# A change to a kernel

A Trainium2 kernel in raw Bass. Each change is traced through the code before it is run; then its result is given, and at the end why.

## The inputs

From the reference program:

~~~python
D_MODEL = 2048
BATCH = 1
SEQ = 512
DEPTH = 1
HEAD_DIM = 64
DIFF_HEADS = D_MODEL // 4 // (2 * HEAD_DIM)
FOX_HEADS = D_MODEL // 4 // HEAD_DIM
NSA_HEADS = D_MODEL // 2 // HEAD_DIM
NSA_GROUPS = 4
NSA_HPG = NSA_HEADS // NSA_GROUPS
CMP_BLOCK = 32
CMP_STRIDE = 16
CMP_HIDDEN = 256
SEL_BLOCK = 64
SEL_TOPK = 16
WINDOW = 512
QBLK = 128
NUM_BUCKETS = 32
MAX_DISTANCE = 128
N_GROUPS = 8
EXPERTS_PER_GROUP = 8
N_EXPERTS = N_GROUPS * EXPERTS_PER_GROUP
TOP_K_EXPERTS = 2
D_EXPERT = D_MODEL // 8
MOE_CHUNK = 128
RMS_EPS = 1e-6
NEG_INF = -1e30
SEL_FORCE = 1e4
D_IN = sum(SPLIT_SIZES)
D_MIX = DIFF_HEADS * 2 * HEAD_DIM + FOX_HEADS * HEAD_DIM + NSA_HEADS * HEAD_DIM
kernel_name = "hybrid_diff_fox_nsa_hmoe"
_drawn_inputs = setup_inputs
def setup_inputs(seed: int = 0) -> dict:
    key = jax.random.key(seed)
    ks = jax.random.split(key, 24)
    def nrm(k, shape, scale):
        return jax.random.normal(k, shape, jnp.float32) * scale
    return {
        "x": nrm(ks[0], (BATCH, SEQ, D_MODEL), 1.0),
        "ln1": 1.0 + nrm(ks[1], (DEPTH, D_MODEL), 0.02),
        "w_in": nrm(ks[2], (DEPTH, D_MODEL, D_IN), D_MODEL ** -0.5),
        "diff_lambda": nrm(ks[3], (DEPTH, 4, HEAD_DIM), 0.1),
        "diff_subln": 1.0 + nrm(ks[4], (DEPTH, 2 * HEAD_DIM), 0.02),
        "fox_bf": 1.0 + 3.0 * jax.random.uniform(ks[5], (DEPTH, FOX_HEADS), jnp.float32),
        "cmp_pos_k": nrm(ks[6], (DEPTH, CMP_BLOCK, HEAD_DIM), 0.1),
        "cmp_w1_k": nrm(ks[7], (DEPTH, CMP_BLOCK * HEAD_DIM, CMP_HIDDEN), (CMP_BLOCK * HEAD_DIM) ** -0.5),
        "cmp_w2_k": nrm(ks[8], (DEPTH, CMP_HIDDEN, HEAD_DIM), CMP_HIDDEN ** -0.5),
        "cmp_pos_v": nrm(ks[9], (DEPTH, CMP_BLOCK, HEAD_DIM), 0.1),
        "cmp_w1_v": nrm(ks[10], (DEPTH, CMP_BLOCK * HEAD_DIM, CMP_HIDDEN), (CMP_BLOCK * HEAD_DIM) ** -0.5),
        "cmp_w2_v": nrm(ks[11], (DEPTH, CMP_HIDDEN, HEAD_DIM), CMP_HIDDEN ** -0.5),
        "t5_table": nrm(ks[12], (NUM_BUCKETS, DIFF_HEADS + NSA_HEADS), 0.5),
        "w_out": nrm(ks[13], (DEPTH, D_MIX, D_MODEL), D_MIX ** -0.5),
        "ln2": 1.0 + nrm(ks[14], (DEPTH, D_MODEL), 0.02),
        "router_group_w": nrm(ks[15], (DEPTH, D_MODEL, N_GROUPS), D_MODEL ** -0.5),
        "router_group_b": nrm(ks[16], (DEPTH, N_GROUPS), 0.01),
        "router_expert_w": nrm(ks[17], (DEPTH, D_MODEL, N_EXPERTS), D_MODEL ** -0.5),
        "router_expert_b": nrm(ks[18], (DEPTH, N_EXPERTS), 0.01),
        "w_gate": nrm(ks[19], (DEPTH, N_EXPERTS, D_MODEL, D_EXPERT), D_MODEL ** -0.5),
        "w_up": nrm(ks[20], (DEPTH, N_EXPERTS, D_MODEL, D_EXPERT), D_MODEL ** -0.5),
        "w_down": nrm(ks[21], (DEPTH, N_EXPERTS, D_EXPERT, D_MODEL), D_EXPERT ** -0.5),
        "ln_f": 1.0 + nrm(ks[22], (D_MODEL,), 0.02),
    }
def setup_inputs(seed=0):
    import zlib
    import numpy as np
    out = dict(_drawn_inputs(seed))
    spreads = {}
    factors = {'diff_lambda': 8.0,
     'diff_subln': 13.616,
     'cmp_pos_k': 42.181,
     'router_group_b': 16.552,
     'router_expert_b': 27.818,
     'ln_f': 7.974,
     'cmp_w1_k': 2.998,
     'cmp_w2_k': 2.75,
     'cmp_pos_v': 4.65,
     'ln2': 5.193}
    for name, (base, spread) in spreads.items():
        noise = np.random.default_rng([zlib.crc32(name.encode()), seed]).standard_normal(out[name].shape)
        drawn = base * np.exp(spread * noise) if base else spread * noise
        out[name] = __import__('jax').numpy.asarray(drawn.astype(out[name].dtype))
    for name, factor in factors.items():
        out[name] = (out[name] * factor).astype(out[name].dtype)
    return out
~~~

## The kernel

This version passes the check below. Parts that the changes do not touch are left out, as marked.

~~~python
import math
from contextlib import ExitStack
import numpy as np
import concourse.bass as bass
from concourse import mybir
F32 = mybir.dt.float32
F32R = mybir.dt.float32r
BF16 = mybir.dt.bfloat16
I32 = mybir.dt.int32
U32 = mybir.dt.uint32
ALU = mybir.AluOpType
ACT = mybir.ActivationFunctionType
AX_X = mybir.AxisListType.X
P = 128
D = 2048
T = 512
NT = T // P
KT = D // P
HD = 64
# ... lines 20 to 33 left out
N_GROUPS = 8
PER_GROUP = 8
E_ALL = N_GROUPS * PER_GROUP
D_EXPERT = D // 8
# ... lines 38 to 47 left out
CAP = 64
C_IDENT = 0
C_TRI = C_IDENT + P
# ... lines 51 to 56 left out
C_IOTA = C_DIAG + P
# ... lines 58 to 67 left out
STEPS = {"diff": DIFF_STEPS, "fox": FOX_STEPS, "nsa": NSA_STEPS}
UNITS = 4
assert DIFF_HEADS == UNITS and FOX_HEADS == 2 * UNITS and GROUPS == UNITS
HEADS = [(kind, u) for kind in ("diff", "fox", "nsa") for u in range(UNITS)]
ALL = [(g, kind, HEADS[g][1], pr, qb) for g in range(len(HEADS)) for kind, pr, qb in STEPS[HEADS[g][0]]]
START = [[step[0] for step in ALL].index(g) for g in range(len(HEADS))] + [len(ALL)]
FOX0, NSA0 = START[UNITS], START[2 * UNITS]
LOOK = 3
# ... lines 76 to 92 left out
COLUMNS = column_tiles()
# ... lines 94 to 100 left out
def stagings(n, on_act):
    g, name, _ = COLUMNS[n]
# ... lines 103 to 112 left out
def fillings():
    out = [([], []) for _ in range(len(ALL))]
    for g in range(len(HEADS) - 1):
        lo, hi = max(START[g] - LOOK, 0), START[g + 1] - LOOK
        slots = [(n, half) for n in range(lo, hi) for half in range(2 if len(STEPS[HEADS[g][0]]) == NT else 1)]
# ... lines 118 to 125 left out
        slots = slots[:-1]
        tiles = range(FIRST[g + 1], FIRST[g + 2])
        turns = sum(COLUMNS[i][1] == "v" for i in tiles)
        places, at = len(slots) - turns, 0
        for j, i in enumerate(tiles):
            parts = (j + 1) * places // len(tiles) - j * places // len(tiles)
            assert parts > 0
            for a in range(parts):
                n, half = slots[at]
                out[n][half].append((i, a * KT // parts, (a + 1) * KT // parts, False))
                at += 1
            if COLUMNS[i][1] == "v":
                n, half = slots[at]
                out[n][half].append((i, KT, KT, True))
                at += 1
        assert at == len(slots)
# ... lines 142 to 149 left out
def split_parts():
    places = [(n, half) for n in range(len(ALL)) for half in range(2)]
    begins, ends = {}, {}
    for z, (n, half) in enumerate(places):
        for tile, lo, hi, turns in FILL[n][half]:
            if lo == 0:
                begins[tile] = z
            if lo < hi == KT or turns:
                ends[tile] = z
    out = {place: [] for place in places}
    for i in range(SPLIT_V, ALL_TILES):
        window = [z for z in range(ends[i - 2] + (2 if COLUMNS[i - 2][1] == "k" else 1), begins[i]) if places[z][0] < NSA0 or places[z][1] == 1]
        window = window[:-1] if len(window) > 3 else window
        for part in range(4):
            out[places[window[part * len(window) // 4]]].append((i, part))
# ... lines 165 to 168 left out
for a in range(NT + 1):
    for part in range(4):
        step = OUT_FIRST - LOOK * 2 + part if a == 0 else OUT_FIRST + NT * (a - 1) + min(part, 2)
        SPLITS[step, 1].append((ALL_TILES + a, part))
PASSES = T // CAP
PER = PER_GROUP
SLOTS = 6
CHUNKS = 3 * E_ALL
ONCE = (SLOTS,)
# ... lines 178 to 183 stand in the diff
assert 2 * CAP == P and CHUNKS % SLOTS == 0 and PER % 2 == 0
LOAD_ORDER = [(0, 0), (0, 1)] + [load for e in range(1, E_ALL - 2) for load in ((e, 0), (e, 1), (e - 1, 2))]
LOAD_ORDER += [(E_ALL - 3, 2)] + [(e, kind) for e in range(E_ALL - 2, E_ALL) for kind in range(3)]
# ... lines 187 to 192 left out
def signals_of(n):
    return 4 if any(n in pair for pair in QUARTERED) else 1
# ... lines 195 to 201 left out
def constants():
# ... lines 203 to 223 left out
    c[:, C_CANY:C_DIAG] = valid.any(-1).T
    c[:, C_DIAG:C_IOTA] = np.where(p[None, :] <= p[:, None], 0.0, NEG)
    rank = 8 * (p // 64) + p // 4 % 8 + 16 * (p % 4 + 4 * (p // 32 % 2))
    c[:, C_IOTA:C_RANK] = np.arange(CAP)
# ... lines 228 to 233 left out
        self.eng, self.sem, self.base, self.reg, self.per, self.local = eng, sem, 0, None, 0, 0
# ... lines 235 to 250 left out
        self.eng, self.sem = eng, sem
# ... lines 252 to 254 left out
def bcast(ap, axis, n):
    dims = [list(x) for x in ap.ap]
    return bass.AP(ap.tensor, ap.offset, dims[:axis] + [[0, n]] + dims[axis:])
# ... lines 258 to 261 left out
def hybrid_block_moe_kernel(nc, x_in, ln1, w_in, diff_lambda, diff_subln, fox_bf, cmp_pos_k, cmp_w1_k,
# ... lines 263 to 265 left out
    with ExitStack() as ctx:
# ... lines 267 to 270 left out
        def sem(name):
            return ctx.enter_context(nc.semaphore(name))
# ... lines 273 to 275 left out
        KB = 256
        X0, HT0, MIX0, RING0, AT0, END = 0, 32 * KB, 64 * KB, 96 * KB, 128 * KB, 188 * KB
        arena, rounded = {}, {}
        for name, a, b in (("x", X0, HT0), ("ht", HT0, MIX0), ("mix", MIX0, RING0), ("ring", RING0, AT0), ("at", AT0, END)):
            place = -(-nc.sbuf_base // 32) * 32
# ... lines 281 to 320 left out
        xT = region(HT0, 2, KT, HALF)
        xg = [region(MIX0 + 8 * KB * b, D) for b in range(2)]
# ... lines 323 to 325 left out
        pick = region(RING0 + 28 * KB, PER * CAP)
# ... lines 327 to 336 left out
        iota = consts[:, C_IOTA:C_IOTA + E_ALL]
# ... lines 338 to 340 left out
        slot_of_row = consts[:, C_TRI + 3 * P:C_TRI + 3 * P + E_ALL]
# ... lines 342 to 346 left out
        at = [0]
# ... lines 348 to 379 left out
        ln2_sb = tiny(KT)
# ... lines 381 to 387 left out
        row_rstd = tiny(N_GROUPS)
        group_slots = tiny(PER)
        own_weight = [tiny(1) for _ in range(2)]
# ... lines 391 to 405 left out
        slot_hot = region(AT0 + 2 * KB, 2, NT, CAP)
# ... lines 407 to 418 left out
        banks = psum("banks", [P, 8, T])
        S = banks[:, 0:4, :].rearrange("p (a b) t -> p a b t", a=2)
        PT = banks[:, 4:6, :]
        O = banks[:, 6, :].rearrange("p (a b c) -> p a b c", a=2, b=2)
# ... lines 423 to 430 stand in the diff
        def ends_all(c, g, e8):
            return isinstance(c, int) and isinstance(g, int) and (g, e8) == (N_GROUPS - 1, PER - 1)
        def in_pieces(c, g, e8):
            return isinstance(c, int) and isinstance(g, int) and g == N_GROUPS - 1 and e8 >= PER - 2
# ... lines 435 to 443 stand in the diff
        lam_tmp = sb("lam_tmp", [P, 2, HD])
        g_tmp = sb("g_tmp", [P, 6, NT, N_GROUPS])
        r_tmp = sb("r_tmp", [P, 12, NT])
# ... lines 447 to 490 left out
        group_ready, cums_ready, row_hot_ready, rows_ready2, idx_ready = (
            sem("group_ready"), sem("cums_ready"), sem("row_hot_ready"), sem("rows_ready2"), sem("idx_ready"))
        chosen_ready, ranks_ready, most_ready = sem("chosen_ready"), sem("ranks_ready"), sem("most_ready")
# ... lines 494 to 499 stand in the diff
        ex_in = [sem(f"ex_in{s}") for s in range(FAST_SLOTS)]
        piece_in = [[sem(f"piece_in{e}_{k}") for k in range(4)] for e in (E_ALL - 2, E_ALL - 1)]
        tail_in = [sem(f"tail_in{m}") for m in range(2)]
# ... lines 503 to 534 left out
        def _(sp):
# ... lines 536 to 550 left out
            def load(n):
                if n >= RING:
                    sp.wait_ge(projected, n - RING + 1)
                at = 0
# ... lines 555 to 605 left out
            def load_quarters(pair):
                for k in range(4):
                    part = slice(k * KT // 4 * D_EXPERT, (k + 1) * KT // 4 * D_EXPERT)
                    for n in pair:
# ... lines 610 to 616 left out
                        sp.dma_start(chunk[s][:, part], sources[kind][:, e, part]).then_inc(ex_in[s], 16)
# ... lines 618 to 652 left out
            sp.wait_ge(xg_in[0], 16)
# ... lines 654 to 667 left out
            def load_pieces(pair):
                for k in range(4):
                    part = slice(k * KT // 4 * D_EXPERT, (k + 1) * KT // 4 * D_EXPERT)
                    for n in pair:
# ... lines 672 to 674 left out
                        sp.dma_start(chunk[slot_of(n)][:, part], sources[kind][:, e, part]).then_inc(piece_in[e - E_ALL + 2][k], 16)
# ... lines 676 to 708 left out
        def _(pool):
# ... lines 710 to 720 left out
            def gather(c, g, i, b):
                pool.wait_ge(idx_ready, c + 1)
                pool.wait_ge(out_landed, 16 * (c * N_GROUPS + g - 1) if not isinstance(g, int) or g > 0 else 16 * N_GROUPS * c)
                fence(c, g)
                if begins_all(c, g):
                    pool.indirect_dma_start(
                        xg[b], None, x2_dram, bass.IndirectOffsetOnAxis(ap=idx_i[:, 0:1].bitcast(U32), axis=0),
                        bounds_check=T - 1, oob_is_err=False).then_inc(xg_in[b], 16)
                nc.gpsimd.tensor_copy(g_idx[b][:], idx_i[:, bass.ds(g, 1)]).then_inc(g_copied, 1)
                if begins_all(c, g):
                    pool.wait_ge(xg_in[b], 16)
# ... lines 732 to 734 left out
                pool.indirect_dma_start(
                    xg[b], None, x2_dram, bass.IndirectOffsetOnAxis(ap=g_idx[b][:].bitcast(U32), axis=0),
                    bounds_check=T - 1, oob_is_err=False).then_inc(xg_in[b], 16)
# ... lines 738 to 763 left out
        def _(pe):
            mm = nc.tensor.matmul
# ... lines 766 to 812 left out
            def turn(n, width=P):
# ... lines 814 to 866 left out
            def scores(n):
# ... lines 868 to 874 left out
                for half in range(2):
                    rows = slice(half * HD, (half + 1) * HD)
# ... lines 877 to 885 left out
                if kind == "both":
                    W = (qb + 1) * P
                    for win in range(2):
                        for half in range(2):
                            rows = slice(half * HD, (half + 1) * HD)
# ... lines 891 to 907 left out
            def values(n):
# ... lines 909 to 922 left out
                else:
# ... lines 924 to 926 left out
                    for j, (part, kb) in enumerate(blocks):
                        for half in range(2):
                            rows = slice(half * HD, (half + 1) * HD)
# ... lines 930 to 1025 left out
            def add_logits(t):
                pe.wait_ge(x2_copied, 4 * t + 4)
                for k in range(KT):
                    ins = mm(PJ[:, t * R:(t + 1) * R], hT[:, k, t * P:(t + 1) * P], rw_sb[:, k, :],
# ... lines 1030 to 1037 left out
            def place_rows(c):
                pe.wait_ge(row_hot_ready, c + 1)
                fence(c)
                for t in range(NT):
                    ins = mm(acc[:, 2, 0:2 * N_GROUPS], row_hot[:, t, :], placed[:, t, :], start=t == 0, stop=t == NT - 1)
                ins.then_inc(rows_ready2, 1)
            def place_slots(c):
                pe.wait_ge(slots1_ready, c + 1)
                fence(c)
                for t in range(NT):
                    ins = mm(acc[:, 0, 0:E_ALL], row_hot[:, t, :], slots1[:, t, :], start=t == 0, stop=t == NT - 1)
                ins.then_inc(slots_ready, 1)
            def place_marks(c):
                pe.wait_ge(marks_ready, c + 1)
                fence(c)
                for j in range(2 * NT):
                    for side in range(2):
                        ins = mm(acc[side * CAP:(side + 1) * CAP, 1, 0:2 * E_ALL], slot_hot[:, j // NT, j % NT, :],
                                 marks[:, j // NT, j % NT, :], start=j == 0, stop=j == 2 * NT - 1)
                ins.then_inc(spread_ready, 1)
            def keep_busy(n):
                for k in range(n):
                    mm(Oflat[:, 0:P], hT[:, k % (KT // 2), 0:P], ident, start=True, stop=True)
            keep_busy(8)
            pe.wait_ge(group_ready, 1)
            for t in range(NT):
                for i in range(t + 1):
                    ins = mm(acc[:, 3, t * N_GROUPS:(t + 1) * N_GROUPS], before_b[:] if i == t else ones_b[:],
                             group_hot[:, i, :], start=i == 0, stop=i == t)
            for i in range(NT):
                ins = mm(acc[:, 3, NT * N_GROUPS:(NT + 1) * N_GROUPS], ones_b[:], group_hot[:, i, :],
                         start=i == 0, stop=i == NT - 1)
# ... lines 1070 to 1076 stand in the diff
                    ins = mm(PT[:, 1, t * E_ALL:(t + 1) * E_ALL], before_b[:] if i == t else ones_b[:],
                             chosen[:, i, :], start=i == 0, stop=i == t)
            for i in range(NT):
                ins = mm(PT[:, 0, 0:E_ALL], ones_b[:], chosen[:, i, :], start=i == 0, stop=i == NT - 1)
            ins.then_inc(ranks_ready, 1)
# ... lines 1082 to 1105 stand in the diff
                pe.wait_ge(pick_ready, done + 1)
                if first:
                    pe.wait_ge(idx_ready, c + 1)
                pe.wait_ge(xg_in[b], (c * (N_GROUPS // 2) + i) * 16 + 16)
                rows = xg[b].rearrange("r (p k) -> r k p", k=KT)
                for j in range(KT):
# ... lines 1112 to 1115 left out
                    at = last_user(TURN4, j)
                    if at is not None:
                        pe.wait_ge(xT_v if at % 2 else xT_a, copies_ahead(c, g) + (at // 2 + 1))
                    fence(c, g)
                    mm(place[TURN4[j]], rows[:, j, :], pick, start=True, stop=True).then_inc(picked, 1)
            def chunk_landed(c, g, e8, kind):
                slot = (3 * e8 + kind) % SLOTS
                before = (c - 1) * (CHUNKS // SLOTS) + g * (3 * PER // SLOTS) + (SLOT_LOADS[slot] + (3 * e8 + kind) // SLOTS)
                if isinstance(c, int):
                    n = LOAD_PLACE[g * PER + e8, kind]
                    if n in ONCE:
                        pe.wait_ge(once_in, 32)
                        return [part[:, k * D_EXPERT:(k + 1) * D_EXPERT] for part in second_gate for k in range(KT // 2)]
# ... lines 1129 to 1134 left out
            def spread_result(c, g, e8):
# ... lines 1136 to 1139 left out
                for m in range(2):
                    pe.wait_ge(y_v, e * 2 + (m + 1))
                    fence(c, g)
                    for part in (y_high, y_low):
                        for side in range(2):
                            rows = slice(side * CAP, (side + 1) * CAP)
                            ins = mm(acc[:, 2 * m + side, :], spread[e8 % 2][rows, :], part[rows, m, :],
                                     start=e8 == 0 and part is y_high, stop=e8 == PER - 1 and part is y_low)
                    if m == 0 and e8 == PER - 1:
                        ins.then_inc(first_spread, 1)
                ins.then_inc(spread_done, 1)
            def gate_up(c, g, e8):
                gate = chunk_landed(c, g, e8, 0)
# ... lines 1153 to 1163 stand in the diff
                if e8 == 0:
                    for i in range(PER):
                        mm(place[0:CAP, RSTD + i * N_GROUPS:RSTD + (i + 1) * N_GROUPS], pick[:, i * CAP:(i + 1) * CAP], row_rstd,
                           start=True, stop=True)
                for j in range(KT):
                    if picks is not None:
                        pe.wait_ge(xT_v if j % 2 else xT_a, done + j // 2 + 1)
                    if j % 4 == 0 and in_pieces(c, g, e8):
                        pe.wait_ge(piece_in[e8 - PER + 2][j // 4], 32)
                    x = xT[:, 0 if fast(c) else e8 // 4, j, e8 % 4 * CAP:(e8 % 4 + 1) * CAP]
                    mm(place[0:CAP, 0:D_EXPERT], x, gate[j], start=j == 0, stop=j == KT - 1)
                    ins = mm(place[CAP:2 * CAP, 0:D_EXPERT], x, up[j], start=j == 0, stop=j == KT - 1)
                    if begins_all(c, g) and e8 < len(QUARTERED) and j % 4 == 3 and j < KT - 1:
                        ins.then_inc(quarter_used, 1)
                ins.then_inc(gu_done, 1)
            def turn_hidden(c, g, e8):
                pe.wait_ge(hid_done, c * E_ALL + g * PER + e8 + 1)
                fence(c, g)
                for j in range(2):
                    ins = nc.tensor.transpose(gu_bank[e8 % 2][:, D_EXPERT + j * CAP:D_EXPERT + (j + 1) * CAP],
                                              hid[0:CAP, j:D_EXPERT:2], ident[0:CAP, 0:CAP])
                ins.then_inc(hid_transposed, 1)
            def down_product(c, g, e8):
# ... lines 1187 to 1191 left out
                for m in range(2):
                    if ends_all(c, g, e8):
                        pe.wait_ge(tail_in[m], 16)
                    for j in range(2):
                        for side in range(2):
                            ins = mm(PT[side * CAP:(side + 1) * CAP, m, :], hidT[:, j, :],
# ... lines 1198 to 1210 left out
            def group(c, g, i, b, begins, final):
                for e8 in range(PER):
                    if in_pieces(c, g, e8):
                        finish_expert(c, g, e8 - 1, begins)
                        gate_up(c, g, e8)
# ... lines 1216 to 1221 stand in the diff
                    elif not begins:
                        finish_expert(c, g - 1, PER - 1, False)
                    if e8 == PER // 2 - 1 and fast(c):
                        pick_half(g, 1)
                if final:
                    finish_expert(c, g, PER - 1, begins)
                    spread_result(c, g, PER - 1)
                elif fast(c):
# ... lines 1230 to 1236 stand in the diff
            most = pe.value_load(most_i[0:1, 0:1], min_val=0, max_val=T)
            with pe.If(most > CAP):
                with pe.Fori(1, PASSES + 1) as c:
# ... lines 1240 to 1253 left out
        def _(act):
# ... lines 1255 to 1259 left out
            def round_tile(n):
# ... lines 1261 to 1264 left out
                fn(w_high[n % 2][:, :, 0:width], ring[n % RING][:, :, 0:width], ACT.Copy).then_inc(w_rounded, 1)
# ... lines 1266 to 1268 left out
            def round_rows(t):
                for j in range(4):
                    g = 4 * t + j
                    act.wait_ge(hT_transposed, g + 1)
                    fn(hT_high[:, 4 * j:4 * j + 4, t * P:(t + 1) * P],
                       S[:, g // 2 % 2, g % 2, :].rearrange("p (a b) -> p a b", a=4), ACT.Copy).then_inc(hT_rounded, 1)
# ... lines 1275 to 1291 left out
            def take_out(n):
                g, name, _ = COLUMNS[n]
                if name == "misc":
                    act.wait_ge(projected, n + 1)
                    fn(turning[0:MISC, :], PJ[0:MISC, :], ACT.Copy).then_inc(staged_a, 1)
# ... lines 1297 to 1301 left out
                if name == "v":
                    fn(turning, PJ[:], ACT.Copy).then_inc(staged_a, 1)
# ... lines 1304 to 1312 left out
            def take_turned(n):
# ... lines 1314 to 1317 left out
                fn(v_live[g % 3].rearrange("p t n -> p (t n)"), PJ[:], ACT.Copy).then_inc(staged_a, 1)
# ... lines 1319 to 1323 left out
            fn(strip_sb[0:T5_HEADS, :], Oflat[0:T5_HEADS, 0:STRIP], ACT.Copy, scale=-1.0).then_inc(strip_copied, 1)
# ... lines 1325 to 1332 left out
            fn(fg[:].rearrange("p t n -> p (t n)"), PJ[:, 0:NT * MISC], ACT.Copy).then_inc(staged_a, 1)
            act.wait_ge(staged_a, 2)
            fn(gates, fg[:, :, FOX_HEADS:], ACT.Exp, scale=-1.0).then_inc(g_exp, 1)
# ... lines 1336 to 1339 left out
            fn(fz[:, 1], fz[:, 1], ACT.Exp, scale=-1.0).then_inc(f_exp, 1)
# ... lines 1341 to 1351 left out
            fn(negc_sb[0:FOX_HEADS, :], PT[0:FOX_HEADS, 1, :], ACT.Copy, scale=-1.0).then_inc(cum_copied_a, 1)
            act.wait_ge(gelu_in, 1)
            fn(gl_a, gl_a, ACT.Tanh, scale=math.sqrt(2 / math.pi)).then_inc(gelu_tanh, 1)
# ... lines 1355 to 1378 left out
            def copy_pT(n):
# ... lines 1380 to 1384 left out
                fn(cmp_pT if kind == "cmp" else pT[:, 0, 0:w], PT[:, 0, 0:w], ACT.Copy).then_inc(pT_copied_a, 1)
# ... lines 1386 to 1415 left out
            def round_mix(c, t):
                act.wait_ge(out_done, OUTS[START[4 * c] if c < 3 else ALL_STEPS])
                cols = slice(t * P, (t + 1) * P)
                fn(mixT_high_r[:, 4 * c:4 * c + 4, cols], mixT[:, 4 * c:4 * c + 4, cols], ACT.Copy).then_inc(mix_high, 1)
# ... lines 1420 to 1449 left out
            for u, bank in enumerate((PT[:, 0, :], PT[:, 1, :], PJ[:], Oflat)):
                act.wait_ge(diff_turned, u + 1)
                fn(mixT_high_r[:, u, :], bank, ACT.Copy).then_inc(diff_high, 1)
# ... lines 1453 to 1455 left out
            def turn_copy(g):
                t, j = divmod(g, 4)
                act.wait_ge(x2_transposed, g + 1)
                fn(hT[:, 4 * j:4 * j + 4, t * P:(t + 1) * P], turn_banks[j].rearrange("p (a b) -> p a b", a=4), ACT.Copy)\
# ... lines 1460 to 1480 left out
            def copy_picked(c, g, first):
                place = first_banks if first else whole_banks
                for j in range(0, KT, 2):
                    act.wait_ge(picked, picks_ahead(c, g) + (j + 1))
# ... lines 1485 to 1494 stand in the diff
                    act.wait_ge(acc_added, done * NT + (n + 1))
                    if not fast(c) or done or n:
                        act.wait_ge(acc_squared, done * NT + n)
                    fn(acc[:, q, :], xg[b][:, q * T:(q + 1) * T], ACT.Square, accum_out=ss4[:, q:q + 1]).then_inc(acc_squared, 1)
                act.wait_ge(f_ms, done + 1)
                fn(fms, fms, ACT.Sqrt).then_inc(f_root, 1)
            def gate(c, g, e8):
                e = c * E_ALL + g * PER + e8
                place = gu_bank[e8 % 2]
                act.wait_ge(gu_done, e + 1)
                act.wait_ge(hid_done, e)
                if e8 == 0:
                    fn(rstd_of_slot[0:CAP, :], place[0:CAP, RSTD:RSTD + PER * N_GROUPS], ACT.Copy).then_inc(rstd_copied, 1)
                    act.wait_ge(rstd_copied, c * N_GROUPS + g + 1)
                fn(silu[0:CAP, :], place[0:CAP, 0:D_EXPERT], ACT.Silu,
                   scale=rstd_of_slot[0:CAP, bass.ds(e8 * N_GROUPS + g, 1)]).then_inc(silu_done, 1)
                if ends_all(c, g, e8):
                    fn(warm, ident[:, 0:1], ACT.Sqrt)
            def take_result(c, g, e8):
                e = c * E_ALL + g * PER + e8
                act.wait_ge(spread_built, e + 1)
                for m, done in enumerate((half_down, down_done)):
                    act.wait_ge(done, e + 1)
                    fn(y_high[:, m, :], PT[:, m, :], ACT.Copy, scale=own_weight[e8 % 2]).then_inc(y_a, 1)
            def group(c, g, i, b, begins, final):
                for e8 in range(PER):
# ... lines 1521 to 1531 left out
                    if e8 == PER // 2 - 1 and fast(c):
                        copy_half(g, 1)
                if final:
                    take_result(c, g, PER - 1)
                    square_rows(c, g, b)
                elif fast(c):
                    copy_half(g + 1, 0)
                else:
# ... lines 1540 to 1546 stand in the diff
            most = act.value_load(most_i[0:1, 0:1], min_val=0, max_val=T)
            with act.If(most > CAP):
                with act.Fori(1, PASSES + 1) as c:
                    copy_picked(c, 0, True)
# ... lines 1551 to 1560 left out
        def _(dve):
# ... lines 1562 to 1571 left out
            def low_rows(t):
                for j in range(4):
                    g = 4 * t + j
                    dve.wait_ge(hT_rounded, g + 1)
                    cols = (slice(None), slice(4 * j, 4 * j + 4), slice(t * P, (t + 1) * P))
# ... lines 1577 to 1606 left out
            v.tensor_tensor(fz[:, 0], fg[:, :, 0:FOX_HEADS], bcast(bf_sb, 1, NT), ALU.add).then_inc(f_in, 1)
# ... lines 1608 to 1623 left out
            def take_out(n):
                g, name, _ = COLUMNS[n]
# ... lines 1626 to 1657 left out
            def row_max(n):
# ... lines 1659 to 1668 left out
                if kind == "cmp":
# ... lines 1670 to 1672 left out
                    v.tensor_tensor(sc, sc, bcast(cmx, 3, CMP_PAD), ALU.subtract).then_inc(max_ready, 1)
# ... lines 1674 to 1826 left out
            for m in range(NT):
                if m == NT - 2:
                    dve.wait_ge(rw_in, 32)
                    v.tensor_tensor(rw_sb, rw_sb, bcast(ln2_sb, 2, N_GROUPS + E_ALL), ALU.mult).then_inc(rw_ready, 1)
# ... lines 1831 to 1848 left out
            def first_of(onehot, cands, order, tmp, n):
                link(v.tensor_tensor(cands, cands, bcast(order, 1, NT), ALU.mult))
                link(v.tensor_reduce(tmp, cands, AX_X, ALU.max))
                link(v.tensor_tensor(onehot, cands, bcast(tmp, 2, n), ALU.is_equal))
# ... lines 1853 to 1856 left out
            v.tensor_tensor(placed[:, :, 0:N_GROUPS], g_hot, bcast(tok_m[:], 2, N_GROUPS), ALU.mult)
            v.tensor_tensor(placed[:, :, N_GROUPS:], g_hot, bcast(rstd, 2, N_GROUPS), ALU.mult)
            link(v.tensor_tensor(e_all, routed[:, :, N_GROUPS:], bcast(rstd, 2, E_ALL), ALU.mult))
# ... lines 1860 to 1862 left out
            v.tensor_tensor(row_hot, bcast(row_iota, 1, NT), bcast(grank, 2, P), ALU.is_equal).then_inc(row_hot_ready, 1)
            link(v.tensor_tensor(e_all, e_all, bcast(rb_sb[:, N_GROUPS:], 1, NT), ALU.add))
            link(v.tensor_tensor(e_log.rearrange("p t (g e) -> p t g e", g=N_GROUPS),
                                 e_all.rearrange("p t (g e) -> p t g e", g=N_GROUPS), bcast(g_hot, 3, PER_GROUP), ALU.mult))
            own, own_cand, own1, own2 = g_tmp[:, 4], g_tmp[:, 2], own_tops[:, 0], own_tops[:, 1]
            link(v.tensor_reduce(own, e_log.rearrange("p t (g e) -> p t e g", g=N_GROUPS), AX_X, ALU.add))
            def take_rows(c):
                dve.wait_ge(rows_ready2, c + 1)
                v.tensor_copy(row_rstd, acc[:, 2, N_GROUPS:2 * N_GROUPS])
                v.tensor_scalar(idx_i[:], acc[:, 2, 0:N_GROUPS], float(OUT_OF_RANGE), None, ALU.add).then_inc(idx_ready, 1)
            take_rows(0)
            v.tensor_tensor(g_tmp[:, 0], g_log, bcast(g_m, 2, N_GROUPS), ALU.subtract).then_inc(g_max, 1)
# ... lines 1875 to 1880 left out
            def by_group(out, of):
                return v.tensor_tensor(out.rearrange("p t (g e) -> p t g e", g=N_GROUPS), bcast(of, 2, N_GROUPS),
                                       bcast(g_hot, 3, PER_GROUP), ALU.mult)
# ... lines 1884 to 1889 left out
            def build_pick(c, g):
                done = c * N_GROUPS + g
                v.tensor_copy(group_slots, slot_of_row[:, bass.ds(g * PER, PER)]).then_inc(own_slots, 1)
                dve.wait_ge(own_slots, done + 1)
                v.tensor_tensor(pick.rearrange("p (e s) -> p e s", e=PER), bcast(iota, 1, PER), bcast(group_slots, 2, CAP),
                                ALU.is_equal).then_inc(pick_ready, 1)
            dve.wait_ge(ranks_ready, 1)
# ... lines 1897 to 1903 stand in the diff
                    dve.wait_ge(picked, picks_ahead(c, g) + (j + 1))
# ... lines 1905 to 1916 stand in the diff
            dve.wait_ge(g_exped, 1)
            link(v.tensor_reduce(g_sum, g_tmp[:, 1], AX_X, ALU.add))
            dve.wait_ge(e_exped, 1)
# ... lines 1920 to 1925 left out
            v.tensor_tensor(marks[:, :, :, E_ALL:], tops, bcast(wts, 3, E_ALL), ALU.mult)
            v.tensor_tensor(marks[:, :, :, 0:E_ALL], tops, bcast(bcast(rowv1, 2, E_ALL), 1, 2), ALU.mult)\
                .then_inc(marks_ready, 1)
            link(v.tensor_reduce(p_g[:, 0:1], PT[:, 0, 0:E_ALL], AX_X, ALU.max))
            link(v.scalar_tensor_tensor(p_g[:, 0:1], p_g[:, 1:2], -float(P - CAP), p_g[:, 0:1], ALU.add, ALU.max))
# ... lines 1931 to 1935 left out
            def add_rows(c, g, b):
                done = c * N_GROUPS + g
                dve.wait_ge(first_spread, done + 1)
                for q in BANK_ORDER:
                    if q == BANK_ORDER[2]:
                        dve.wait_ge(spread_done, done * PER + PER)
                    xs = xg[b][:, q * T:(q + 1) * T]
                    v.tensor_tensor(xs, xs, acc[:, q, :], ALU.add).then_inc(acc_added, 1)
            def sum_rows(c, g):
                done = c * N_GROUPS + g
                dve.wait_ge(acc_squared, done * NT + NT)
                v.tensor_reduce(fms, ss4, AX_X, ALU.add).then_inc(f_sum, 1)
                dve.wait_ge(f_sum, done + 1)
                v.tensor_scalar(fms, fms, 1.0 / D, EPS, ALU.mult, ALU.add).then_inc(f_ms, 1)
            def build_spread(c, g, e8):
                at = bass.ds(g * PER + e8, 1)
                v.tensor_copy(own_weight[e8 % 2], weight_of_slot[:, at])
                v.tensor_scalar(spread[e8 % 2], row_iota, row_of_slot[:, at], None, ALU.is_equal).then_inc(spread_built, 1)
            def hidden(c, g, e8):
# ... lines 1955 to 1957 left out
                v.tensor_tensor(hid[0:CAP, :], silu[0:CAP, :], gu_bank[e8 % 2][CAP:2 * CAP, 0:D_EXPERT], ALU.mult)\
                    .then_inc(hid_done, 1)
            def copy_hidT(c, g, e8):
                dve.wait_ge(hid_transposed, c * E_ALL + g * PER + e8 + 1)
                v.tensor_copy(hidT, gu_bank[e8 % 2][:, D_EXPERT:D_EXPERT + 2 * CAP].rearrange("p (a b) -> p a b", a=2))\
# ... lines 1963 to 1969 left out
            def last_norm(c, g, b):
                done = c * N_GROUPS + g
                dve.wait_ge(f_root, done + 1)
                v.reciprocal(frstd, fms).then_inc(f_rec, 1)
                if begins_all(c, g):
                    dve.wait_ge(lnf_in, 16)
                dve.wait_ge(f_rec, done + 1)
                v.scalar_tensor_tensor(xg[b], xg[b], frstd, lnf_sb, ALU.mult, ALU.mult).then_inc(f_out, 1)
            def group(c, g, i, b, final, begins):
# ... lines 1979 to 1984 stand in the diff
                    if in_pieces(c, g, e8):
                        build_spread(*before)
                        split_result(*before)
# ... lines 1988 to 2000 left out
                    if e8 == PER // 2 - 1 and fast(c):
                        copy_half(g, 1)
                    if not final and e8 == 4:
                        build_pick(c, g + 1)
# ... lines 2005 to 2008 left out
                if fast(c) and not final:
                    copy_half(g + 1, 0)
# ... lines 2011 to 2020 left out
            with dve.If(most > CAP):
                link(v.tensor_scalar(rowv, grank, float(CAP), None, ALU.add))
                with dve.Fori(1, PASSES + 1) as c:
                    link.loop(c - 1, 5)
                    link(v.tensor_scalar(rowv, rowv, -float(CAP), None, ALU.add))
                    link(v.tensor_scalar(rowv1, rowv, 1.0, None, ALU.add))
                    v.tensor_tensor(row_hot, bcast(cap_rows, 1, NT), bcast(rowv, 2, P), ALU.is_equal).then_inc(row_hot_ready, 1)
                    v.tensor_tensor(slots1, chosen[:], bcast(rowv1, 2, E_ALL), ALU.mult).then_inc(slots1_ready, 1)
# ... lines 2029 to 2066 left out
~~~

## The check

Each version is built for the chip and then run in the instruction-level simulator with its race detector on. The run must end, and the outputs must be finite and agree with the reference within bounds. A version can fail by a data race, a semaphore race, a deadlock, NaN or inf, wrong values, a read of memory that it has not written, or a refusal by the build. The simulator fills memory that was never written with NaN and refuses most reads of bytes that still belong to an earlier tile. The race detector takes semaphore waits and drains, with what follows from them, as order. Queue order serves between TensorE's matmuls and transposes, except in the row-tile case below; on another engine it does not order a compute instruction's write after an earlier compute instruction's read, whatever the distance. It also counts as data races, when nothing orders them, two engines on one PSUM bank and 32-partition quadrant, reads included; two matmuls from different row tiles of one tiling mode into one bank and quadrant; and two Pool instructions in which different Q7 cores both read or both write the same 16 partitions, the cores being counted from each operand's start partition. A wait on an engine's compute instruction covers its earlier compute instructions. Most reads of SBUF or PSUM bytes last written under another tensor's name are refused, padding included.

## Change 1, to the kernel above

~~~diff
--- before.py
+++ after.py
@@ -178,6 +178,8 @@
 FAST_SLOTS = SLOTS + 2
 HALF = PER // 2 * CAP
 BANK_ORDER = (0, 1, 2, 3)
+FIRST_PARTS = ((0, 2 * CAP), (2 * CAP, HALF))
+FIRST_MORE = len(FIRST_PARTS) - 1
 TURN4 = (0, 1, 2, 3) * 3 + (0, 2, 3, 0)
 def last_user(turn, j):
     return max((i for i in range(j) if turn[i] == turn[j]), default=None)
@@ -423,8 +425,7 @@
         PJ = banks[:, 7, :]
         acc = banks[:, 0:4, :]
         first_banks = (banks[:, 6, :], PJ, banks[:, 2, :], banks[:, 3, :])
-        def half_places(g, h):
-            return (whole_banks if h or g else first_banks, TURN4)
+        first_places = (banks[:, 6, :], banks[:, 2, :], banks[:, 3, :], banks[:, 0, :])
         RSTD = D_EXPERT + 2 * CAP
         whole_banks = (banks[:, 6, :], PJ, PT[:, 0, :], PT[:, 1, :])
         gu_bank = (PJ, banks[:, 6, :])
@@ -435,9 +436,12 @@
         def fast(c):
             return isinstance(c, int)
         def picks_ahead(c, g):
-            return g * 2 * KT if fast(c) else (c * N_GROUPS + g) * KT + N_GROUPS * KT
+            return g * 2 * KT + (FIRST_MORE * KT if g else 0) if fast(c) else (c * N_GROUPS + g) * KT + N_GROUPS * KT + FIRST_MORE * KT
         def copies_ahead(c, g):
-            return g * KT if fast(c) else (c * N_GROUPS + g) * (KT // 2) + N_GROUPS * KT // 2
+            return g * KT + (FIRST_MORE * KT // 2 if g else 0) if fast(c) else ((c * N_GROUPS + g) * (KT // 2) + N_GROUPS * KT // 2
+                                                                               + FIRST_MORE * KT // 2)
+        def half_after(g, h):
+            return h * (KT // 2) + (FIRST_MORE * KT // 2 if h and not g else 0)
         def begins_all(c, g):
             return isinstance(c, int) and isinstance(g, int) and g == 0
         unit0 = {FIRST[0] + 1: S[:, 0, 0, :], FIRST[0] + 2: S[:, 1, 0, :]}
@@ -494,6 +498,7 @@
         slots1_ready, slots_ready, marks_ready, spread_ready = (sem("slots1_ready"), sem("slots_ready"),
                                                                 sem("marks_ready"), sem("spread_ready"))
         g_copied, xg_in, out_landed = sem("g_copied"), [sem(f"xg_in{b}") for b in range(2)], sem("out_landed")
+        first_picks = sem("first_picks")
         rstd_copied, own_slots, pick_ready, picked = (sem("rstd_copied"), sem("own_slots"),
                                                            sem("pick_ready"), sem("picked"))
         xT_a, xT_v = sem("xT_a"), sem("xT_v")
@@ -1070,7 +1075,7 @@
             ins.then_inc(cums_ready, 1)
             keep_busy(3)
             place_rows(0)
-            keep_busy(16)
+            keep_busy(11)
             pe.wait_ge(chosen_ready, 1)
             for t in range(NT):
                 for i in range(t + 1):
@@ -1082,24 +1087,35 @@
             keep_busy(4)
             place_slots(0)
             keep_busy(6)
+            first_rows = xg[0].rearrange("r (p k) -> r k p", k=KT)
+            def pick_first(part, j):
+                lo, hi = FIRST_PARTS[part]
+                if j == 0:
+                    pe.wait_ge(first_picks, part + 1)
+                if part == 0 and j == 0:
+                    pe.wait_ge(idx_ready, 1)
+                    pe.wait_ge(xg_in[0], 16)
+                at = part * KT + j - len(first_places)
+                if at >= 0:
+                    pe.wait_ge(xT_v if at % 2 else xT_a, at // 2 + 1)
+                mm(first_places[j % 4][:, 0:hi - lo], first_rows[:, j, :], pick[:, lo:hi], start=True, stop=True).then_inc(picked, 1)
             def pick_half(g, h):
                 pe.wait_ge(pick_ready, g + 1)
-                pe.wait_ge(idx_ready, 1)
-                pe.wait_ge(xg_in[g % 2], g // 2 * 16 + 16)
-                place, turn = half_places(g, h)
                 rows = xg[g % 2].rearrange("r (p k) -> r k p", k=KT)
+                if not h:
+                    pe.wait_ge(xg_in[g % 2], g // 2 * 16 + 16)
                 for j in range(KT):
-                    if (h or g) and j == TURN4.index(0):
+                    if j == TURN4.index(0):
                         pe.wait_ge(hid_done, g * PER + PER // 2 * h)
-                    if (h or g) and j == TURN4.index(2):
+                    if j == TURN4.index(2):
                         pe.wait_ge(y_v, 2 * (g * PER + PER // 2 * h - 1) - 1)
-                    if (h or g) and j == TURN4.index(3):
+                    if j == TURN4.index(3):
                         pe.wait_ge(y_v, 2 * (g * PER + PER // 2 * h - 1))
-                    i = last_user(turn, j)
+                    i = last_user(TURN4, j)
                     if i is not None:
-                        pe.wait_ge(xT_v if i % 2 else xT_a, copies_ahead(0, g) + h * 8 + i // 2 + 1)
+                        pe.wait_ge(xT_v if i % 2 else xT_a, copies_ahead(0, g) + half_after(g, h) + i // 2 + 1)
                     slots = pick[:, h * HALF:(h + 1) * HALF]
-                    mm(place[turn[j]][:, 0:HALF], rows[:, j, :], slots, start=True, stop=True).then_inc(picked, 1)
+                    mm(whole_banks[TURN4[j]][:, 0:HALF], rows[:, j, :], slots, start=True, stop=True).then_inc(picked, 1)
             def pick_rows(c, g, i, b, first):
                 done = c * N_GROUPS + g
                 place = first_banks if first else whole_banks
@@ -1153,11 +1169,15 @@
                 up = chunk_landed(c, g, e8, 1)
                 place = gu_bank[e8 % 2]
                 picks = e8 // (PER // 2) if fast(c) and e8 % (PER // 2) == 0 else None
-                done = copies_ahead(c, g) + (picks or 0) * (KT // 2)
+                done = copies_ahead(c, g)
+                if picks:
+                    done += half_after(g, picks)
+                if begins_all(c, g) and any(e8 * CAP == lo for lo, _ in FIRST_PARTS[1:]):
+                    picks, done = -1, KT // 2
                 if e8 == 0 and not fast(c):
                     pe.wait_ge(xT_a, done + 8)
                     pe.wait_ge(xT_v, done + 8)
-                if picks is not None:
+                if picks is not None and (g or e8 >= PER // 2):
                     i = max(j for j in range(KT) if TURN4[j] == 1)
                     pe.wait_ge(xT_v if i % 2 else xT_a, done + i // 2 + 1)
                 fence(c, g)
@@ -1216,6 +1236,9 @@
                         continue
                     gate_up(c, g, e8)
                     if begins_all(c, g) and e8 == 0:
+                        for part in range(1, len(FIRST_PARTS)):
+                            for j in range(KT):
+                                pick_first(part, j)
                         place_marks(c)
                     if e8:
                         finish_expert(c, g, e8 - 1, begins)
@@ -1230,7 +1253,8 @@
                     pick_half(g + 1, 0)
                 else:
                     pick_rows(c, g + 1, i + b, 1 - b, False)
-            pick_half(0, 0)
+            for j in range(KT):
+                pick_first(0, j)
             for g in range(N_GROUPS):
                 group(0, g, g // 2, g % 2, g == 0, g == N_GROUPS - 1)
             pe.wait_ge(most_ready, 1)
@@ -1485,10 +1509,14 @@
                     fn(xT[:, :, j, :], place[TURN4[j]].rearrange("p (h s) -> p h s", h=2), ACT.Copy, scale=ln2_sb[:, j:j + 1])\
                         .then_inc(xT_a, 1)
             def copy_half(g, h):
-                place, turn = half_places(g, h)
                 for j in range(0, KT, 2):
-                    act.wait_ge(picked, picks_ahead(0, g) + h * KT + j + 1)
-                    fn(xT[:, 0, j, :], place[turn[j]][:, 0:HALF], ACT.Copy, scale=ln2_sb[:, j:j + 1]).then_inc(xT_a, 1)
+                    act.wait_ge(picked, picks_ahead(0, g) + 2 * half_after(g, h) + j + 1)
+                    fn(xT[:, 0, j, :], whole_banks[TURN4[j]][:, 0:HALF], ACT.Copy, scale=ln2_sb[:, j:j + 1]).then_inc(xT_a, 1)
+            def copy_first(part):
+                lo, hi = FIRST_PARTS[part]
+                for j in range(0, KT, 2):
+                    act.wait_ge(picked, part * KT + j + 1)
+                    fn(xT[:, 0, j, lo:hi], first_places[j % 4][:, 0:hi - lo], ACT.Copy, scale=ln2_sb[:, j:j + 1]).then_inc(xT_a, 1)
             def square_rows(c, g, b):
                 done = c * N_GROUPS + g
                 for n, q in enumerate(BANK_ORDER):
@@ -1540,7 +1568,8 @@
                     copy_picked(c, g + 1, False)
             act.wait_ge(e_diff, 1)
             fn(r_tmp[:, 4], r_tmp[:, 3], ACT.Exp).then_inc(e_exped, 1)
-            copy_half(0, 0)
+            for part in range(len(FIRST_PARTS)):
+                copy_first(part)
             for g in range(N_GROUPS):
                 group(0, g, g // 2, g % 2, g == 0, g == N_GROUPS - 1)
             act.wait_ge(most_ready, 1)
@@ -1897,7 +1926,16 @@
             v.scalar_tensor_tensor(slots1, ranks, 1.0, chosen[:], ALU.add, ALU.mult).then_inc(slots1_ready, 1)
             dve.wait_ge(slots_ready, 1)
             link(v.tensor_scalar(slot_of_row, acc[:, 0, 0:E_ALL], -1.0, None, ALU.add))
-            build_pick(0, 0)
+            v.tensor_copy(group_slots, slot_of_row[:, 0:PER]).then_inc(own_slots, 1)
+            dve.wait_ge(own_slots, 1)
+            pick_by_slots = pick.rearrange("p (e s) -> p e s", e=PER)
+            for lo, hi in FIRST_PARTS:
+                es = slice(lo // CAP, hi // CAP)
+                v.tensor_tensor(pick_by_slots[:, es, :], bcast(iota, 1, es.stop - es.start),
+                                bcast(group_slots[:, es], 2, CAP), ALU.is_equal).then_inc(first_picks, 1)
+            es = slice(HALF // CAP, PER)
+            v.tensor_tensor(pick_by_slots[:, es, :], bcast(iota, 1, PER - es.start), bcast(group_slots[:, es], 2, CAP),
+                            ALU.is_equal).then_inc(pick_ready, 1)
             def copy_picked(c, g, first):
                 place = first_banks if first else whole_banks
                 for j in range(1, KT, 2):
@@ -1905,12 +1943,17 @@
                     v.tensor_scalar(xT[:, :, j, :], place[TURN4[j]].rearrange("p (h s) -> p h s", h=2), ln2_sb[:, j:j + 1], None,
                                     ALU.mult).then_inc(xT_v, 1)
             def copy_half(g, h):
-                place, turn = half_places(g, h)
                 for j in range(1, KT, 2):
-                    dve.wait_ge(picked, picks_ahead(0, g) + h * KT + j + 1)
-                    v.tensor_scalar(xT[:, 0, j, :], place[turn[j]][:, 0:HALF], ln2_sb[:, j:j + 1], None, ALU.mult)\
+                    dve.wait_ge(picked, picks_ahead(0, g) + 2 * half_after(g, h) + j + 1)
+                    v.tensor_scalar(xT[:, 0, j, :], whole_banks[TURN4[j]][:, 0:HALF], ln2_sb[:, j:j + 1], None, ALU.mult)\
                         .then_inc(xT_v, 1)
-            copy_half(0, 0)
+            def copy_first(part):
+                lo, hi = FIRST_PARTS[part]
+                for j in range(1, KT, 2):
+                    dve.wait_ge(picked, part * KT + j + 1)
+                    v.tensor_scalar(xT[:, 0, j, lo:hi], first_places[j % 4][:, 0:hi - lo], ln2_sb[:, j:j + 1], None, ALU.mult)\
+                        .then_inc(xT_v, 1)
+            copy_first(0)
             link(v.tensor_tensor(cand2, tops, bcast(ranks, 1, 2), ALU.mult))
             link(v.tensor_reduce(rank_f[:], cand2, AX_X, ALU.add))
             v.tensor_tensor(slot_hot, bcast(bcast(iota, 1, NT), 1, 2), bcast(rank_f[:], 3, CAP), ALU.is_equal)
@@ -1979,6 +2022,8 @@
                 for e8 in range(PER):
                     before = None if e8 == 0 and begins else (c, g, e8 - 1) if e8 else (c, g - 1, PER - 1)
                     if begins_all(c, g) and e8 == 0:
+                        for part in range(1, len(FIRST_PARTS)):
+                            copy_first(part)
                         take_marks(c)
                     if before:
                         copy_hidT(*before)
~~~

### Trace

Step 1, the hunks in order.
- Constants: `FIRST_PARTS = ((0, 128), (128, 256))`, `FIRST_MORE = 1`.
- PSUM: `half_places` goes. `first_places` is banks 6, 2, 3, 0. `gu_bank` stays (bank 7, bank 6).
- Counts: `picks_ahead`, `copies_ahead` and the new `half_after` allow for 16 more picks and 8 more copies per copying engine.
- New semaphore `first_picks`. `keep_busy(16)` becomes 11.
- PE: `pick_first` is added; `pick_half` loses its first-trip cases and the `idx_ready` wait.
- `gate_up`: new `done`, and the bank wait is restricted.
- PE `group`: part 1 is picked after `gate_up` of expert 0, before `place_marks`.
- ACT: `copy_first` for parts 0 and 1, back to back, before the groups.
- DVE: `pick` is built in three writes; `copy_first(0)` comes early and `copy_first(1)` inside group 0 ahead of `take_marks`.

Step 2, the counts. For group 0, part 0 gives picks 1..16 and `xT_a`, `xT_v` 1..8. Part 1 gives picks 17..32 and copies 9..16. Half 1 gives picks 33..48 and copies 17..24. `half_after(0,1)` = 8+8 = 16, and twice that is 32, so `copy_half(0,1)` at j=0 waits for pick 33. For g=1, `picks_ahead` = 32+16 = 48 and `copies_ahead` = 16+8 = 24. For g=7, 224+16 = 240 picks lie before. The slow path gives 256+16 = 272 picks at c=1, g=0 with c*8 added, which follows the same rule. The counts agree.

Step 3, `pick` is now built in pieces. Does expert 0 read unwritten columns? `gate_up` at e8=0 reads `pick[:, i * CAP:(i + 1) * CAP]` for all eight i, and `pick_first(0, j)` waits only on `first_picks` ≥ 1. Yet `pick_first(0, 5)` has at = 1 and waits `xT_v` ≥ 1, which DVE raises in `copy_first(0)`, issued after the write that carries `pick_ready`. A wait on an engine's compute instruction covers its earlier compute instructions, so all 512 columns are written. The same DVE chain covers `row_rstd`, and `idx_ready` is awaited directly.

Step 4, bank 0 as a pick bank. `place_slots` writes `acc[:, 0, 0:E_ALL]`; DVE reads it into `slot_of_row` before it raises `first_picks`. Pick j=3 of part 0 comes after PE's wait for `first_picks` ≥ 1. Bank 2's reader, `take_rows`, is earlier on DVE as well, hence covered by the same wait. Bank 1, used by `place_marks`, is not among the four.

Step 5, part 0 by hand.
- j=0..3 go to banks 6, 2, 3, 0 with no copy wait.
- j=4 has at=0: `xT_a` ≥ 1, the copy of j=0 from bank 6.
- j=15 has at=11: `xT_v` ≥ 6, the copy of j=11 from bank 0.

Parity matches: even j is copied by ACT, odd by DVE. `gate_up(0)` into bank 7 has `picks` = 0 and `done` = 0, and waits `j // 2 + 1` per j, so by j=15 both engines have finished part 0. The restricted bank wait is skipped for e8=0; bank 7 holds no pick of part 0, so that removal is harmless here.

Step 6, part 1 by hand, on PE after `gate_up(0)`.
- j=0: at=12, `xT_a` ≥ 7 (part 0's j=12, bank 6).
- j=8: at=20, `xT_a` ≥ 11 (part 1's j=4).
- j=12: at=24, `xT_a` ≥ 13 (part 1's j=8); the matmul writes bank 6, columns 0..127, all 128 partitions.
- j=13: `xT_v` ≥ 13. j=14: `xT_a` ≥ 14 (j=10). j=15: at=27, `xT_v` ≥ 14 (j=11).

ACT's copy of j=12 waits `picked` ≥ 29, reads bank 6 and raises `xT_a` to 15. No pick of part 1 awaits 15. Who awaits it before bank 6 is next written?

Step 7, the next writer of bank 6. After part 1, PE runs `place_marks(0)`, which waits `marks_ready` ≥ 1; DVE raises that before it enters group 0, hence before `copy_first(1)`, and the ACT `Exp` it depends on is ahead of both ACT copies. For e8=0 in a beginning group neither `finish_expert` branch runs, and e8=0 is not `PER // 2 - 1`. The loop goes on to `gate_up(0, 0, 1)`, whose `place` is `gu_bank[1]`, bank 6.

Its waits: `chunk_landed` twice, for weights. `picks`: 1 % 4 is not 0, so None. The new clause asks 1*64 == 128, which is false; it fires only for e8=2. So `if picks is not None` waits nothing, both before and inside the j loop. `in_pieces` needs g=7. The RSTD block needs e8=0.

So `mm(place[0:CAP, 0:D_EXPERT], x, gate[j], ...)` writes bank 6 partitions 0..63, and the `up` product writes 64..127, columns 0..255, over the bytes of pick 12 that ACT may still be reading.

Step 8, could the part of `chunk_landed` that is left out supply the order? Those lines are not printed. What is visible of it concerns weight DMAs: `once_in`, the slot's load count. Expert 1's gate and up are early loads in `LOAD_ORDER`, before the slots are reused, so nothing printed makes them depend on an ACT copy. ACT's `gate` of expert 0 follows the copies on ACT, but PE awaits its effect only in `turn_hidden` through `hid_done`, reached after `gate_up(1)`. No path orders the copy of j=12 before that write. The Trainium skill's PSUM page says two engines on one bank and 32-partition quadrant at once collide, and that the hardware neither arbitrates nor stalls. The pair is unordered both as bytes and as a bank.

Step 9, the remaining places. Expert 2 waits `xT_*` ≥ 8 + j//2 + 1 and ends at 16; it reads xT columns 128..191, correctly ordered. Expert 3 follows it. `spread_result` of expert 0 writes banks 0, 2, 3 after `y_v`, which DVE raises after its `copy_first(1)`; the ACT `y_high` it uses follows ACT's copies, so those banks close. `pick_half(0,1)` waits `hid_done` ≥ 4 at j=0 for bank 6. At e8=4, `done` = 16 and the bank-7 wait is kept. No cycle appears: ACT and DVE part 1 copies need only picks that PE issues after `gate_up(0)`, which needs only part 0. The copy operands are fp32 PSUM reads by ACT and DVE, which are legal.

Step 10, weighing. Counts, `pick` coverage and banks 0, 2, 3 hold. The fault is bank 6: expert 1's gate and up products overwrite it with no wait on ACT's last part 1 copy out of it (j=12, `xT_a` = 15). The missing order exists on every schedule, so the race detector is forecast to report it before any wrong value would show.

Verdict before the run: it fails with a data race (chance of passing: 5 in 100).

### Result

The version failed with a data race.

~~~text
PsumBankConflict: PSUM bank conflict (core 0): PE WRITE(banks) and the earlier Activation READ(banks) both use PSUM bank 6, partitions 0-31, and nothing orders them: the earlier instruction is Activation instruction #590 and engine PE is only synchronized with Activation instructions through #589.
Prior Instruction I-17171 : ACT Activation wait:S[picked]>=29 out=[dt.float32@ht_region_set+3200:[[8192, 128], [1, 128]]] in=[dt.float32@banks_set+3072:[[4096, 128], [1, 128]], 0, dt.float32@small_set+597:[[896, 128], [1, 1]], 0] func=ActivationFunctionType.Copy  update:S[xT_a]++1
Current Instruction I-6868 :  PE Matmult wait:S[ex_in3]>=16 out=[dt.float32@banks_set+3072:[[4096, 64], [1, 256]]] in=[dt.float32@at_region_set+11264:[[15360, 128], [1, 256]], dt.float32@ht_region_set+64:[[8192, 128], [1, 64]]] start_tensor_calc=True stop_tensor_calc=False tile_size=(128, 64) tile_position=(0, 0) 
~~~

## Trying a fix

Step 7 found this fault. PE Matmult I-6868 is expert 1's first gate product in bank 6; Activation I-17171, instruction #590, waiting for picked 29, is the part 1 copy of j=12. PE is synchronized only through #589, so it lacks `xT_a` ≥ 15.

~~~diff
--- before.py
+++ after.py
@@ -1178,4 +1178,7 @@
                     pe.wait_ge(xT_a, done + 8)
                     pe.wait_ge(xT_v, done + 8)
+                if begins_all(c, g) and e8 == 1:
+                    i = max(j for j in range(KT) if j % len(first_places) == 0)
+                    pe.wait_ge(xT_a, FIRST_MORE * KT // 2 + i // 2 + 1)
                 if picks is not None and (g or e8 >= PER // 2):
                     i = max(j for j in range(KT) if TURN4[j] == 1)
~~~

For expert 1 of group 0, i = 12 and the wait is 8 + 6 + 1 = 15, the increment of the reported copy. It stands before both products, so bank 6 is ordered. ACT needs only pick 29, which PE has already issued, so no cycle arises. Banks 0, 2 and 3 close through `y_v`, and bank 7 holds no first pick. The left-out lines, where a hidden second fault could sit, are the remaining risk. Chance of passing: 87 in 100.

The patched version passed the check.

The run confirms that `xT_a` ≥ 15 closes the reported pair, and no second fault or deadlock showed behind it on the paths that this run took; the patched version was not run on a chip. The patch cures the fault without order to spare: 15 is the last copy out of bank 6. It gives up the overlap of that copy with expert 1's first products, and keeps both parts of the split. A wait just before `place_marks(c)` would also order the pair, but would hold back more.

## Why change 1 failed

The deciding rule is in the check and in the Trainium skill's PSUM page: different engines on one bank and quadrant must be ordered, and the chip does not arbitrate. Before the change all picks of the first half came before expert 0's `gate_up`, whose per-j waits, up to `xT_a` ≥ 8 at j=14, covered every ACT copy. On a chip, by that page, an overlap of the two raises an error and mostly gives the reader wrong data; not run.

The trace in hindsight. Steps 6 to 8 decided it: they followed bank 6 to its next writer, not only to the reader of the copied columns.

Step 8 rested partly on the left-out lines of `chunk_landed`. The message settles that doubt: the matmul's printed wait is on `ex_in3`, a weight load, and nothing orders it after the copy. The patched version passed with that one wait added.

To carry over. When a pick is split so that a later part reuses PSUM banks between two experts' products, check for each bank that the next write to it, of whatever kind, is ordered after the last copy out of it, by a wait of its own or by what follows from earlier waits; order for the product that reads the copied columns is not enough.
